# A change to a kernel

A Trainium2 kernel in raw Bass. Each change is traced through the code before it is run; then its result is given, and at the end why.

## The inputs

From the reference program:

~~~python
D_MODEL = 2048
BATCH = 1
SEQ = 256
DEPTH = 1
CHUNK = 64
N_META = 16
LEFT_PAD = CHUNK - N_META
Q_BLOCK = 128
MLA_HEADS = 16
Q_LORA = 512
KV_LORA = 512
QK_NOPE = 128
QK_ROPE = 64
V_HEAD = 128
MLA_WIDTH = MLA_HEADS * V_HEAD
MLA_SCALE = (QK_NOPE + QK_ROPE) ** -0.5
RET_HEADS = 8
RET_DK = 256
RET_DV = 256
RET_WIDTH = RET_HEADS * RET_DV
ROPE_BASE = 10000.0
IN_SIZES = (Q_LORA, KV_LORA, QK_ROPE, RET_HEADS * RET_DK, RET_HEADS * RET_DK, RET_WIDTH, RET_WIDTH, D_MODEL, D_MODEL)
IN_WIDTH = sum(IN_SIZES)
N_GROUPS = 4
EXPERTS_PER_GROUP = 8
N_EXPERTS = N_GROUPS * EXPERTS_PER_GROUP
TOP_K = 2
D_FF_EXPERT = 512
MOE_BLOCK = 128
ALPHA = (2.0 * DEPTH) ** 0.25
BETA = (8.0 * DEPTH) ** -0.25
LN_EPS = 1e-5
kernel_name = 'hybrid_mla_retention_hmoe_deepnorm'
_drawn_inputs = setup_inputs
def setup_inputs(seed: int = 0) -> dict:
    key = jax.random.key(seed)
    ks = jax.random.split(key, 24)
    f32 = jnp.float32
    def nrm(k, shape, scale):
        return jax.random.normal(k, shape, f32) * scale
    return {
        'x': nrm(ks[0], (BATCH, SEQ, D_MODEL), 1.0),
        'meta': nrm(ks[1], (N_META, D_MODEL), 1.0),
        'ln_in_g': 1.0 + nrm(ks[2], (D_MODEL,), 0.02),
        'ln_in_b': nrm(ks[3], (D_MODEL,), 0.02),
        'w_in': nrm(ks[4], (DEPTH, D_MODEL, IN_WIDTH), D_MODEL ** -0.5),
        'w_uq': nrm(ks[5], (DEPTH, Q_LORA, MLA_HEADS * (QK_NOPE + QK_ROPE)), Q_LORA ** -0.5),
        'w_ukv': nrm(ks[6], (DEPTH, KV_LORA, MLA_HEADS * (QK_NOPE + V_HEAD)), KV_LORA ** -0.5),
        'cq_g': 1.0 + nrm(ks[7], (DEPTH, Q_LORA), 0.02),
        'ckv_g': 1.0 + nrm(ks[8], (DEPTH, KV_LORA), 0.02),
        'ret_gn_g': 1.0 + nrm(ks[9], (DEPTH, RET_WIDTH), 0.02),
        'w_pa': nrm(ks[10], (DEPTH, MLA_WIDTH, D_MODEL), BETA * MLA_WIDTH ** -0.5),
        'w_pb': nrm(ks[11], (DEPTH, RET_WIDTH, D_MODEL), BETA * RET_WIDTH ** -0.5),
        'w_out': nrm(ks[12], (DEPTH, D_MODEL, D_MODEL), BETA * D_MODEL ** -0.5),
        'ln1_g': 1.0 + nrm(ks[13], (DEPTH, D_MODEL), 0.02),
        'ln1_b': nrm(ks[14], (DEPTH, D_MODEL), 0.02),
        'w_group': nrm(ks[15], (DEPTH, D_MODEL, N_GROUPS), D_MODEL ** -0.5),
        'b_group': nrm(ks[16], (DEPTH, N_GROUPS), 0.01),
        'w_expert': nrm(ks[17], (DEPTH, D_MODEL, N_EXPERTS), D_MODEL ** -0.5),
        'b_expert': nrm(ks[18], (DEPTH, N_EXPERTS), 0.01),
        'w1': nrm(ks[19], (DEPTH, N_EXPERTS, D_MODEL, D_FF_EXPERT), D_MODEL ** -0.5),
        'w3': nrm(ks[20], (DEPTH, N_EXPERTS, D_MODEL, D_FF_EXPERT), D_MODEL ** -0.5),
        'w2': nrm(ks[21], (DEPTH, N_EXPERTS, D_FF_EXPERT, D_MODEL), BETA * D_FF_EXPERT ** -0.5),
        'ln2_g': 1.0 + nrm(ks[22], (DEPTH, D_MODEL), 0.02),
        'ln2_b': nrm(ks[23], (DEPTH, D_MODEL), 0.02),
    }
def setup_inputs(seed=0):
    import zlib
    import numpy as np
    out = dict(_drawn_inputs(seed))
    spreads = {}
    factors = {'w_uq': 2.671,
     'cq_g': 8.0,
     'ckv_g': 8.0,
     'ret_gn_g': 32.166,
     'b_expert': 16.603,
     'ln2_g': 22.495,
     'ln2_b': 22.981,
     'b_group': 40.806}
    for name, (base, spread) in spreads.items():
        noise = np.random.default_rng([zlib.crc32(name.encode()), seed]).standard_normal(out[name].shape)
        drawn = base * np.exp(spread * noise) if base else spread * noise
        out[name] = __import__('jax').numpy.asarray(drawn.astype(out[name].dtype))
    for name, factor in factors.items():
        out[name] = (out[name] * factor).astype(out[name].dtype)
    return out
~~~

## The kernel

This version passes the check below. Parts that the changes do not touch are left out, as marked.

~~~python
from contextlib import ExitStack
import concourse.bass as bass
from concourse import mybir
F32 = mybir.dt.float32
F32R = mybir.dt.float32r
I32 = mybir.dt.int32
U32 = mybir.dt.uint32
ALU = mybir.AluOpType
ACT = mybir.ActivationFunctionType
AXX = mybir.AxisListType.X
P = 128
D_MODEL = 2048
KD = D_MODEL // P
N_META = 16
SEQ = 256
TT = SEQ // P
LT = N_META + SEQ
X0, X1 = N_META, N_META + P
EPS = 1e-5
ALPHA = 2.0 ** 0.25
# ... lines 21 to 26 left out
RET_PAIRS = H_RET // 2
# ... lines 28 to 38 left out
U = 2048
RING1 = 4
# ... lines 41 to 45 left out
N_KV = N_KR + 1
N_Q = N_KV + MLA_PAIRS
N_GA = N_Q + MLA_PAIRS
N_PA = N_GA + 16
N_RET = N_PA + 16
N_GB = N_RET + 16 * RET_PAIRS
N_OUT = N_GB + 32
# ... lines 53 to 56 left out
class Chain:
    def __init__(self, eng, sem):
        self.eng, self.sem, self.count, self.shift = eng, sem, 0, 0
    def after(self, ins):
        ins.then_inc(self.sem, 1)
        self.count += 1
        self.eng.wait_ge(self.sem, self.count + self.shift)
# ... lines 64 to 68 left out
def moe_trunk(nc, ins, out):
# ... lines 70 to 72 left out
    def place(name, shape, at, dtype=F32):
        size = 4
        for s in shape[1:]:
            size *= s
        assert base + at + size <= end, (name, base + at + size, end)
        return nc.alloc_sbuf_tensor_at(name, shape, dtype, offset=base + at)
    def sem(name):
        return ctx.enter_context(nc.semaphore(name))
    with ctx:
        raw1 = place("raw1", [P, RING1, U], 0)
        wl = place("wl", [P, RING1, U], 0, F32R)
        wh = place("wh", [P, RING1, U], 65536, F32R)
        hth = place("hth", [P, KD, LT], 98304, F32R)
        htl = place("htl", [P, KD, LT], 115712, F32R)
        oth = place("oth", [P, KD, SEQ], 133120, F32R)
# ... lines 88 to 90 left out
        mrg = place("mrg", [P, TT, D_MODEL], 165888)
# ... lines 92 to 129 left out
        onat = place("onat", [P, 2, TT, DK], R0 + 15360)
        obt = place("obt", [P, 2, SEQ], R0 + 19456)
        K0 = 204800
# ... lines 133 to 148 stand in the diff
        mv = place("mv", [P, 3, 2], K0 + 6848)
        var = place("var", [P, 4], K0 + 6880)
        rstd = place("rstd", [P, 4], K0 + 6912)
        half = place("half", [P, 4], K0 + 6944)
        gst = place("gst", [P, TT, 6], K0 + 6976)
# ... lines 154 to 160 stand in the diff
        s_msk = sem("s_msk")
        s_raw = [sem(f"s_raw{i}") for i in range(RING1)]
        s_wh = sem("s_wh")
        s_wl = sem("s_wl")
        s_wused = sem("s_wused")
# ... lines 166 to 177 left out
        s_cn = sem("s_cn")
        s_ch = sem("s_ch")
        s_cl = sem("s_cl")
# ... lines 181 to 187 stand in the diff
        s_vc = sem("s_vc")
        s_rotd = sem("s_rotd")
        s_qr = sem("s_qr")
# ... lines 191 to 214 left out
        w_in, w_uq, w_ukv = ins["w_in"][0], ins["w_uq"][0], ins["w_ukv"][0]
        w_pa, w_pb, w_out = ins["w_pa"][0], ins["w_pb"][0], ins["w_out"][0]
        def rows(w, u, c0, width=512):
            return w[512 * u:512 * (u + 1), bass.ds(c0, width)].rearrange("(k p) n -> p k n", p=P)
# ... lines 219 to 225 stand in the diff
                  (gng[:, :], ins["ret_gn_g"])]
        N_CONST = len(CONSTS)
        XR = (10, 22)
# ... lines 229 to 235 left out
        xh1 = place("xh1", [P, TT, KD, P], 98304, F32R)
        xl1 = place("xl1", [P, TT, KD, P], 114688, F32R)
        xg = place("xg", [P, 2, KD, 2, 2 * SLOTS], 131072, F32R)
# ... lines 239 to 277 left out
        before = place("before", [P, P], K0 + 3072)
# ... lines 279 to 281 left out
        nxf = place("nxf", [1, 4], K0 + 5664)
        nxi = place("nxi", [1, 4], K0 + 5696, I32)
        tokm = place("tokm", [P, TT], K0 + 5152)
# ... lines 285 to 290 stand in the diff
        s_h1 = sem("s_h1")
        s_ws = sem("s_ws")
# ... lines 293 to 299 stand in the diff
        s_xl1 = sem("s_xl1")
        s_lg = sem("s_lg")
        s_r1 = sem("s_r1")
# ... lines 303 to 354 left out
        FIRST_BANK = (7, 6, 5, 4, 3, 2, 7, 6)
        G_FIRST = (8, 9, 10, 11, 16, 18, 20, 22)
        def sync_experts(sp):
            def load(turn, x, src):
                n = 24 * turn + x if isinstance(turn, int) else None
                if n is not None and n < RING2:
                    if n < 4:
                        sp.wait_ge(s_ob, 2 * RET_PAIRS + 1)
                    else:
                        sp.wait_ge(s_wused, N_UNITS)
                else:
                    if n == RING2:
                        sp.wait_ge(s_h1, TT)
                        sp.wait_ge(s_lg, 1)
                        sp.dma_start(ln2g[:, :], ins["ln2_g"].broadcast_to([P, D_MODEL])).then_inc(s_ln2, 16)
# ... lines 370 to 393 left out
            sp.wait_ge(s_nx, 1)
# ... lines 395 to 398 left out
            sp.wait_ge(s_all, 1)
            for t in range(TT):
                for r in range(2):
                    sp.dma_start(yrow[:, t, r, :], yscr[SEQ * r + P * t:SEQ * r + P * (t + 1), :]).then_inc(s_y[2 * t + r], 16)
            sp.dma_start(ln2b[:, :], ins["ln2_b"].broadcast_to([P, D_MODEL])).then_inc(s_ln2b, 16)
            rows_out = out[0].rearrange("(t p) d -> p t d", p=P)
            for i in range(2 * TT):
                sp.wait_ge(s_fin, i + 1)
                t, c = i // 2, slice(D_MODEL // 2 * (i % 2), D_MODEL // 2 * (i % 2 + 1))
                sp.dma_start(rows_out[:, t, c], acc[:, t, c]).then_inc(s_res, 16)
            sp.wait_ge(s_res, 16 * 2 * TT)
# ... lines 410 to 444 left out
        def scalar_experts(act):
            def hi(turn, x):
# ... lines 447 to 449 left out
                if isinstance(turn, int) and 24 * turn + x < HELD:
                    act.wait_ge(s_wused, N_UNITS)
                else:
                    done(act, turn, x - HELD)
                nc.scalar.activation(wh2[:, x % HELD, :], raw2[:, slot2(x), :], ACT.Copy).then_inc(s_wh2, 1)
            def gathered(g, par, q, bank=None):
                act.wait_ge(s_gt, 8 * g + q + 1)
                nc.scalar.activation(xg[:, par, 2 * q:2 * q + 2, :, :],
                                     ps[:, bank or 7 - q % 2, :].rearrange("p (k a c) -> p k a c", k=2, a=2),
                                     ACT.Copy).then_inc(s_xg, 1)
            def copy_up(turn, x, j, v):
                done(act, turn, x)
                need(act, s_hm, j)
                nc.scalar.activation(ab[:, v, :], ps[:, v, :], ACT.Copy).then_inc((s_ac, s_bc)[v], 1)
# ... lines 464 to 466 left out
            def outputs(turn, x, j, par, before_):
                done(act, turn, x)
                need(act, s_scat[par], 16 * before_)
                nc.scalar.activation(yall[0:SLOTS, par, :].rearrange("p (b c) -> p b c", b=4), ps[0:SLOTS, 2:6, :],
                                     ACT.Copy, scale=wsc[0:SLOTS, par:par + 1]).then_inc(s_yc, 1)
# ... lines 472 to 515 left out
            for t in range(TT):
                act.wait_ge(s_h1, t + 1)
                nc.scalar.activation(xh1[:, t, :, :], mrg[:, t, :].rearrange("q (p k) -> q k p", k=KD),
                                     ACT.Copy).then_inc(s_xh1, 1)
# ... lines 520 to 530 left out
            nc.scalar.activation(yrow[:, 0, 0, :], acc[:, 0, :], ACT.Identity, accum_out=mv[:, 0, 0:1]).then_inc(s_sum, 1)
            act.wait_ge(s_mean, 1)
            nc.scalar.activation(yrow[:, 0, 1, :], acc[:, 0, :], ACT.Square, bias=negmu[:, 0:1],
                                 accum_out=mv[:, 0, 1:2]).then_inc(s_sq2, 1)
        def vector_experts(dve, own):
# ... lines 536 to 538 left out
            nc.vector.tensor_scalar_add(var[:, 0:2], mv[:, 0:2, 1], EPS).then_inc(s_var, 1)
# ... lines 540 to 547 left out
            def stream(t):
                nc.vector.scalar_tensor_tensor(mrg[:, t, :], mrg[:, t, :], rstd[:, t:t + 1], ln1b[:, :], ALU.mult,
                                               ALU.add).then_inc(s_h1, 1)
# ... lines 551 to 715 left out
            def collect(t, r):
# ... lines 717 to 720 left out
                else:
                    nc.vector.tensor_tensor(acc[:, t, :], acc[:, t, :], yrow[:, t, r, :], ALU.add).then_inc(s_acc, 1)
            def normal(t, c):
                h = slice(D_MODEL // 2 * c, D_MODEL // 2 * (c + 1))
                nc.vector.scalar_tensor_tensor(acc[:, t, h], acc[:, t, h], rstd[:, t:t + 1], ln2b[:, h], ALU.mult,
                                               ALU.add).then_inc(s_fin, 1)
# ... lines 727 to 730 left out
            nc.vector.tensor_scalar_mul(negmu[:, 0:1], mv[:, 0, 0:1], -1.0 / D_MODEL).then_inc(s_mean, 1)
# ... lines 732 to 740 left out
            nc.vector.tensor_scalar(var[:, 0:1], mv[:, 0, 1:2], 1.0 / D_MODEL, EPS, ALU.mult, ALU.add).then_inc(s_var, 1)
# ... lines 742 to 754 left out
        def tensor_experts(pe, turn_stream, logits):
# ... lines 756 to 767 left out
            def gather(g, q, *waits):
# ... lines 769 to 772 left out
                bank = ps[:, 7 - q % 2, :].rearrange("p (k a h s) -> p k a h s", k=2, a=2, h=2)
# ... lines 774 to 780 left out
            def first_gather(q, h):
                bank = ps[:, FIRST_BANK[q], :].rearrange("p (k a h s) -> p k a h s", k=2, a=2, h=2)
# ... lines 783 to 789 left out
            def unit(turn, x, pairs_, start, stop):
# ... lines 791 to 796 left out
                for i, (o, s, c) in enumerate(pairs_):
                    st, sp_ = (start and (i == 0 or not one)), (stop and (i == 3 or not one))
                    if raw:
                        m = nc.tensor.matmul(o, s.bitcast(F32), raw2[:, slot2(x), c:c + 512], start=st, stop=sp_,
                                             skip_group_check=True)
                    else:
                        nc.tensor.matmul(o, s, wh2[:, x % HELD, c:c + 512], start=st, stop=False, skip_group_check=True)
                        m = nc.tensor.matmul(o, s, wl2[:, slot2(x), c:c + 512], start=False, stop=sp_,
                                             skip_group_check=True)
# ... lines 806 to 811 left out
            def mix(turn, j, a, *waits):
# ... lines 813 to 822 left out
                for t in range(TT):
                    m = nc.tensor.matmul(ps[:, 7, 0:2], pd[:, t, a, :], wdc[:, t, a, :], start=t == 0, stop=t == 1,
                                         skip_group_check=True)
                m.then_inc(s_hm, 1)
            def pair(turn, par, first=False, early=False):
                for x in body(first):
# ... lines 829 to 844 left out
                    if early and k == 8:
                        pe.wait_ge(s_mxr, 1)
                        nc.tensor.transpose(ps[0:1, 5, 0:P], rs[:, 18:19], ident[:, :]).then_inc(s_mxt, 1)
# ... lines 848 to 910 left out
        def more_loads(n):
            split = {N_KR: 1, **{N_Q + g: 2 for g in range(MLA_PAIRS)}}
            return sum(m for x, m in split.items() if x <= n and x % RING1 == n % RING1)
        @block.sync
        def _(sp):
            def load(n, turn, dst, src):
                need(sp, s_wused, n - RING1 + 1 + 4 * turn if n >= RING1 or not isinstance(turn, int) or turn else 0)
                sp.dma_start(dst, src).then_inc(s_raw[n % RING1], 16)
            def job(n, turn, w, c0):
                for u in range(4):
                    load(n + u, turn, unit_view(raw1, (n + u) % RING1), rows(w, u, c0))
            sp.dma_start(xme[:, :], ins["meta"]).then_inc(s_x[TT], 16)
# ... lines 923 to 928 stand in the diff
            kr_src = w_in[:, C_KR:C_KR + ROPE].rearrange("(k p) n -> p k n", p=P)
            sp.dma_start(kr_dst[:, :, 0:ROPE], kr_src).then_inc(s_raw[N_KR % RING1], 16)
            sp.dma_start(kr_dst[:, :, ROPE:2 * ROPE], kr_src).then_inc(s_raw[N_KR % RING1], 16)
            for g in range(MLA_PAIRS):
                load(N_KV + g, 0, unit_view(raw1, (N_KV + g) % RING1), rows(w_ukv, 0, 512 * g))
            for g in range(MLA_PAIRS):
                n = N_Q + g
                sp.wait_ge(s_wused, n - RING1 + 1)
                dst = unit_view(raw1, n % RING1, 384)
                src = rows(w_uq, 0, 384 * g, 384)
                head = NOPE + ROPE
                for to, at, width in ((0, 0, head), (head + ROPE, head, NOPE), (head, head + NOPE, ROPE)):
                    sp.dma_start(dst[:, :, to:to + width], src[:, :, at:at + width]).then_inc(s_raw[n % RING1], 16)
            with sp.Fori(1, 4 + 1) as i:
                job(N_GA, i - 1, w_in, C_GA + 512 * i - 512)
            with sp.Fori(1, 4 + 1) as i:
                job(N_PA, i - 1, w_pa, 512 * i - 512)
            sp.wait_ge(s_oa, H_MLA + 1)
            sp.dma_start(decay[:, :, :], ins["decay"]).then_inc(s_dec, 16)
            sp.dma_start(decay_m[:, :, :], ins["decay_m"]).then_inc(s_dec, 16)
            with sp.Fori(1, RET_PAIRS + 1) as i:
                for j, c in enumerate((C_RK, C_RQ, C_RV, C_RG)):
                    job(N_RET + 4 * j, 4 * (i - 1), w_in, c + 512 * i - 512)
# ... lines 952 to 959 stand in the diff
            def hi(n, turn=0):
                landed = 16 * (n // RING1 + 1 + turn + more_loads(n))
                act.wait_ge(s_raw[n % RING1], landed)
                need(act, s_wused, n - RING1 + 1 + 4 * turn if n >= RING1 else 0)
                c = 4 * unit_width(n)
                nc.scalar.activation(wh[:, n % RING1, 0:c], raw1[:, n % RING1, 0:c], ACT.Copy).then_inc(s_wh, 1)
            def affine(b):
                act.wait_ge(s_tr, b + 1)
                need(act, s_hl, b - 3)
                nc.scalar.activation(ht_tmp[:, b % 4, :], ps[:, b % 4, 0:LT], ACT.Identity, bias=lnb[:, b:b + 1],
                                     scale=lng[:, b:b + 1]).then_inc(s_hv, 1)
            def latents(j, last):
                act.wait_ge(s_wused, last + 1)
# ... lines 973 to 978 left out
            def latent_hi(j, count):
                act.wait_ge(s_cn, KR * count)
                nc.scalar.activation((cqh, ckh)[j][:, :, :], csq[:, j, :, :], ACT.Copy).then_inc(s_ch, 1)
            def key_copy(g):
                act.wait_ge(s_wused, N_KV + g + 1)
                b = 4 * (g % 2)
                nc.scalar.activation(kn[:, 2 * g:2 * g + 2, :], ps[:, b:b + 2, 0:LT], ACT.Copy).then_inc(s_kc, 1)
            def query_copy(g):
                act.wait_ge(s_wused, N_Q + g + 1)
                b = 2 * (g % 4)
                nc.scalar.activation(qro[:, 2 * g + 1, :], ps[:, b + 1, 0:SEQ], ACT.Copy).then_inc(s_qc, 1)
                nc.scalar.activation(qn[:, 2 * g:2 * g + 2, :], ps[:, b, :].rearrange("p (a q) -> p a q", a=2),
                                     ACT.Copy).then_inc(s_qc, 1)
            def softmax(h):
                act.wait_ge(s_mx, h + 1)
                need(act, s_pt, h - 1)
                for t, (c0, c1) in enumerate(((0, KT0), (KT0, KT0 + KT1))):
# ... lines 996 to 999 left out
            def transposed(h):
                act.wait_ge(s_pt, h + 1)
                need(act, s_pv, h - 1)
                nc.scalar.activation(pt[:, h % 2, :], ps[:, 4 + h % 2, 0:3 * P], ACT.Copy)
                nc.scalar.activation(ptm[:, h % 2, :], ps[0:N_META, 6 + h % 2, SEQ:2 * SEQ],
                                     ACT.Copy).then_inc(s_ptc, 1)
            def sigmoid_a(c):
                act.wait_ge(s_wused, N_GA + 4 * (c + 1))
# ... lines 1008 to 1013 stand in the diff
                    hi(b // 4)
            for n in range(N_GA):
# ... lines 1016 to 1021 left out
                if n == N_KV:
                    act.wait_ge(s_wused, N_KR + 1)
                    nc.scalar.activation(krt[:, :], ps[:, 4, 0:LT], ACT.Copy).then_inc(s_krc, 1)
# ... lines 1025 to 1030 left out
                if n < 2:
                    for b in range(4 * n + 8, 4 * n + 12):
                        affine(b)
# ... lines 1034 to 1040 stand in the diff
                    latent_hi(0, 2)
            for i in range(H_MLA + 2):
                if i == 0:
# ... lines 1044 to 1053 left out
            def values(g, x):
                act.wait_ge(s_task, 10 * g + x + 1)
                if x < 2:
                    nc.scalar.activation(vn[:, x, :], ps[:, 6 + x, :], ACT.Copy).then_inc(s_vn, 1)
                else:
                    nc.scalar.activation(vnm[:, :], ps[0:N_META, 6, :], ACT.Copy).then_inc(s_vn, 1)
            def ret_gate(g):
                act.wait_ge(s_wused, N_RET + 16 * (g + 1))
                nc.scalar.activation(sil[:, :, :], ps[:, 0:2, :], ACT.Sigmoid).then_inc(s_sig, 1)
            def retention(turn, first=False):
                for k in range(16):
                    hi(N_RET + k + 2, 4 * turn)
                    if k == 12:
                        act.wait_ge(s_wused, N_RET + 12 + 16 * turn)
                        act.wait_ge(s_rqr, turn + 1)
                        nc.scalar.activation(vt[:, :, :], ps[:, 2:6, 0:LT], ACT.Copy).then_inc(s_vt, 1)
# ... lines 1070 to 1073 left out
            def gates(turn, first=False):
                for k in range(8):
# ... lines 1076 to 1078 left out
                    hi(N_GB + k + 2, 2 * turn)
                    if k == 4:
                        act.wait_ge(s_wused, N_GB + 4 + 8 * turn)
# ... lines 1082 to 1084 left out
            with act.Fori(1, RET_PAIRS) as i:
                retention(i)
            gates(0, first=True)
            with act.Fori(1, 4) as i:
                gates(i)
# ... lines 1090 to 1108 stand in the diff
        @block.vector
        def _(dve):
            own = Chain(dve, s_dve)
            def lo(n, turn=0):
                dve.wait_ge(s_wh, n + 1 + 4 * turn)
                c = 4 * unit_width(n)
                nc.vector.tensor_tensor(wl[:, n % RING1, 0:c], raw1[:, n % RING1, 0:c],
                                        wh[:, n % RING1, 0:c].bitcast(F32), ALU.subtract).then_inc(s_wl, 1)
            nc.vector.memset(half[:, :], -0.5).then_inc(s_half, 1)
            for c, s in enumerate((s_oa, s_ob, s_g, s_m)):
# ... lines 1119 to 1121 left out
            def moments(t, r, x):
# ... lines 1123 to 1127 left out
                nc.vector.tensor_scalar_add(var[0:r, t:t + 1], mv[0:r, t, 1:2], EPS).then_inc(s_var, 1)
# ... lines 1129 to 1138 left out
            def split_input(b):
                dve.wait_ge(s_hv, b + 1)
                nc.vector.tensor_scalar_mul(hth[:, b, :], ht_tmp[:, b % 4, :], 1.0).then_inc(s_hh, 1)
                dve.wait_ge(s_hh, b + 1)
                nc.vector.tensor_tensor(htl[:, b, :], ht_tmp[:, b % 4, :], hth[:, b, :].bitcast(F32),
                                        ALU.subtract).then_inc(s_hl, 1)
# ... lines 1145 to 1148 left out
            def mean_square(j, count):
                dve.wait_ge(s_ss, count)
                nc.vector.tensor_scalar(crs[:, j, :], ps[:, SS_BANK[j], 0:LT], 1.0 / RANK, EPS, ALU.mult,
                                        ALU.add).then_inc(s_sv, 1)
# ... lines 1153 to 1158 left out
            def latent_lo(j, count):
                dve.wait_ge(s_ch, count)
                h, l = ((cqh, cql), (ckh, ckl))[j]
                nc.vector.tensor_tensor(l[:, :, :], csq[:, j, :, :], h[:, :, :].bitcast(F32),
                                        ALU.subtract).then_inc(s_cl, 1)
            def rotary_key():
# ... lines 1165 to 1167 left out
                nc.vector.tensor_tensor(kr[:, :], krt[:, :], krt2[:, :], ALU.add).then_inc(s_kr, 1)
            def value_copy(g):
                dve.wait_ge(s_wused, N_KV + g + 1)
# ... lines 1171 to 1173 left out
            def rotary_queries(g):
# ... lines 1175 to 1179 left out
                nc.vector.tensor_tensor(dst, dst, raw, ALU.add).then_inc(s_qr, 1)
# ... lines 1181 to 1193 left out
            def store_head(h):
# ... lines 1195 to 1197 left out
                nc.vector.tensor_tensor(otl[:, h, :], src, oth[:, h, :].bitcast(F32), ALU.subtract).then_inc(s_oa, 1)
            def merge_a(c):
                dve.wait_ge(s_wused, N_PA + 4 * (c + 1))
# ... lines 1201 to 1203 left out
            for n in range(N_GA):
# ... lines 1205 to 1212 left out
                    rotary_queries(n - N_Q - 2)
                lo(n + 2)
                if n < 2:
# ... lines 1216 to 1224 stand in the diff
                    latent_lo(1, 1)
                if n == N_KV:
                    scale_latents(0, 2)
# ... lines 1228 to 1244 left out
            def merge_b(turn):
                dve.wait_ge(s_wused, N_GB + 8 * (turn + 1))
                dst = mrg[:, :, bass.ds(512 * turn, 512)]
                own.after(nc.vector.tensor_tensor(gtmp[:, :, :], ps[:, 2:4, :], gate[:, :, :], ALU.mult))
                nc.vector.tensor_tensor(dst, dst, gtmp[:, :, :], ALU.add).then_inc(s_m, 1)
# ... lines 1250 to 1257 left out
            def rope(dst, banks, width, c0, done):
# ... lines 1259 to 1267 left out
                nc.vector.tensor_tensor(dst[:, :, 1, :], dst[:, :, 1, :], tb, ALU.add).then_inc(done, 1)
# ... lines 1269 to 1300 left out
            def store_retained(g, a):
# ... lines 1302 to 1309 left out
                nc.vector.tensor_tensor(otl[:, blk, :], obt[:, :, :], oth[:, blk, :].bitcast(F32),
                                        ALU.subtract).then_inc(s_ob, 1)
# ... lines 1312 to 1326 left out
            def retention(turn, first=False):
                for k in range(16):
# ... lines 1329 to 1331 left out
                    if k == 4:
                        dve.wait_ge(s_wused, N_RET + 4 + 16 * turn)
# ... lines 1334 to 1338 left out
                    if k == 8:
                        dve.wait_ge(s_wused, N_RET + 8 + 16 * turn)
# ... lines 1341 to 1344 left out
            with dve.Fori(1, RET_PAIRS) as i:
# ... lines 1346 to 1349 left out
            with dve.Fori(1, 4) as i:
                own.enter(1, i - 1)
                gates(i)
                own.leave(3)
            for b in range(KD):
# ... lines 1355 to 1368 stand in the diff
                dve.wait_ge(s_c2, 16 * 12)
                for c, v in ((1, b1t), (0, g1t)):
                    own.after(nc.vector.tensor_tensor(gwr[:, :, :], wr[:, :, :],
                                                      v[:, :].unsqueeze(2).broadcast_to([P, KD, G]), ALU.mult))
                    m = nc.vector.tensor_reduce(wsum[:, c, :], gwr[:, :, :].rearrange("p k n -> p n k"), AXX, ALU.add)
                    if c:
                        own.after(m)
# ... lines 1376 to 1381 stand in the diff
                    router_sums()
                if k == 6:
                    dve.wait_ge(s_wsp, 1)
                    nc.vector.tensor_copy(wsumb[:, :, :], ps[:, 7, 0:2 * (N_GROUPS + N_EXP)].rearrange(
                        "p (a n) -> p a n", a=2)).then_inc(s_wsc, 1)
            copy_out(3)
            vector_experts(dve, own)
        @block.gpsimd
        def _(pool):
# ... lines 1391 to 1393 left out
            def inverse_roots(count, c0, c1):
                pool.wait_ge(s_var, count)
                nc.gpsimd.tensor_tensor(rstd[:, c0:c1], var[:, c0:c1], half[:, c0:c1], ALU.pow).then_inc(s_rstd, 1)
# ... lines 1397 to 1407 left out
        def _(pe):
            def t_unit(n, turn, u, banks, c0=0, width=LT):
# ... lines 1410 to 1418 left out
                m.then_inc(s_wused, 1)
            def n_unit(n, turn, u, bank, srcs, c0, between=None):
                sh, sl = srcs
                need(pe, s_wl, n + 1 + 4 * turn)
                for k in range(4):
                    if k and between:
                        between(4 * u + k - 1)
                    for t in range(TT):
                        c = c0 + P * t
                        for j, (s, w) in enumerate(((sh, wh), (sh, wl), (sl, wh))):
                            m = nc.tensor.matmul(ps[:, bank + t, :], s[:, 4 * u + k, c:c + P],
                                                 w[:, n % RING1, 512 * k:512 * (k + 1)],
                                                 start=u == 0 and k == 0 and j == 0,
                                                 stop=u == 3 and k == 3 and j == 2, skip_group_check=True)
                m.then_inc(s_wused, 1)
            def turn_input(b):
                need(pe, s_hv, b - 3)
                nc.tensor.transpose(ps[:, b % 4, 0:X0], xme[:, P * b:P * (b + 1)], ident[0:N_META, 0:N_META])
                for t in range(TT):
                    m = nc.tensor.transpose(ps[:, b % 4, X0 + P * t:X0 + P * (t + 1)],
                                            xin[:, t, P * b:P * (b + 1)], ident[:, :])
                m.then_inc(s_tr, 1)
            def square_sums(j, count):
                pe.wait_ge(s_lat, count)
                for b in range(KR):
                    m = nc.tensor.matmul(ps[:, SS_BANK[j], 0:LT], ones[:, :], csq[:, j, b, :],
# ... lines 1445 to 1454 stand in the diff
                    for b in range(4 * u + 8, 4 * u + 12):
                        turn_input(b)
# ... lines 1457 to 1461 left out
            for k in range(KD):
                for j, (w, s) in enumerate(((wh, hth), (wh, htl), (wl, hth))):
                    m = nc.tensor.matmul(ps[:, 4, 0:LT], w[:, N_KR % RING1, P * k:P * (k + 1)], s[:, k, :],
                                         start=k == 0 and j == 0, stop=k == KD - 1 and j == 2)
            m.then_inc(s_wused, 1)
# ... lines 1467 to 1481 left out
            def values(g):
                n, bank = N_KV + g, 4 * (g % 2) + 2
# ... lines 1484 to 1487 left out
                for r, b, col, c, opens in ((P, 0, 0, X0, True), (P, 0, 2 * VH, X1, False), (N_META, 1, 0, 0, True)):
                    for k in range(4):
                        for j, (s, w) in enumerate(((ckh, w4[0]), (ckh, w4[1]), (ckl, w4[0]))):
                            m = nc.tensor.matmul(ps[0:r, bank + b, col:col + 2 * VH], s[:, k, c:c + r],
                                                 w[:, k, :, NOPE:NOPE + VH],
                                                 start=opens and k == 0 and j == 0, stop=k == 3 and j == 2,
                                                 skip_group_check=True)
                m.then_inc(s_wused, 1)
            def queries(g):
                n, bank = N_Q + g, 2 * (g % 4)
# ... lines 1498 to 1504 left out
                for b, col, opens, part in ((0, 0, True, 0), (0, SEQ, False, 2), (1, 0, True, 1)):
                    for k in range(4):
                        c = 384 * k + P * part
                        for j, (w, s) in enumerate(((wh, cqh), (wh, cql), (wl, cqh))):
                            m = nc.tensor.matmul(ps[:, bank + b, col:col + SEQ], w[:, n % RING1, c:c + P], s[:, k, X0:LT],
                                                 start=opens and k == 0 and j == 0, stop=k == 3 and j == 2,
                                                 skip_group_check=True)
                m.then_inc(s_wused, 1)
            def rotate(g):
                pe.wait_ge(s_qc, 2 * g + 1)
                nc.tensor.matmul(ps[:, 2 * (g % 4) + 1, SEQ:2 * SEQ], rot[:, :], qro[:, 2 * g + 1, :], start=True,
                                 stop=True, skip_group_check=True).then_inc(s_rotd, 1)
# ... lines 1517 to 1542 left out
            def weigh(h):
# ... lines 1544 to 1549 left out
                nc.tensor.matmul(o[:, P:SEQ], vx[:, 1, v], pt[:, h % 2, SEQ:3 * P], start=False, stop=True,
                                 skip_group_check=True).then_inc(s_pv, 1)
# ... lines 1552 to 1608 left out
            def ret_values(g, x):
                r, c0, bank = ((P, X0, 6), (P, X1, 7), (N_META, 0, 6))[x]
# ... lines 1611 to 1637 left out
            def retain(g, a):
                pe.wait_ge(s_std, 3 * g + 3)
                v = slice(DK * a, DK * (a + 1))
                for t in range(TT):
                    o = ps[:, 6 + a, DK * t:DK * (t + 1)]
                    nc.tensor.matmul(o, stm[:, a, P * t:P * (t + 1)], vnm[:, v], start=True, stop=False,
                                     skip_group_check=True)
                    m = nc.tensor.matmul(o, st[:, a, P * t:P * (t + 1)], vn[:, 0, v], start=False, stop=t == 0,
                                         skip_group_check=True)
                m = nc.tensor.matmul(o, st[:, a, 2 * P:3 * P], vn[:, 1, v], start=False, stop=True,
                                     skip_group_check=True)
# ... lines 1649 to 1688 left out
            with pe.Fori(1, RET_PAIRS) as i:
                retention(i)
            gates(0, first=True)
            with pe.Fori(1, 4) as i:
                gates(i)
            pe.wait_ge(s_m, 9)
            for b in range(KD):
                need(pe, s_mtl, b - 7)
                for t in range(TT):
                    m = nc.tensor.transpose(ps[:, b % 8, P * t:P * (t + 1)], mrg[:, t, P * b:P * (b + 1)],
# ... lines 1699 to 1708 stand in the diff
                                                mrg[:, t, 512 * j + P * b:512 * j + P * (b + 1)], ident[:, :])
                m.then_inc(s_yt, 1)
            def logits(j):
                pe.wait_ge(s_ytc, j + 1)
                for t in range(TT):
                    for b in range(4 * j, 4 * j + 4):
                        m = nc.tensor.matmul(ps[:, t, 0:N_GROUPS + N_EXP], yt[:, b, P * t:P * (t + 1)], gwr[:, b, :],
                                             start=b == 0, stop=b == KD - 1, skip_group_check=True)
                if j == 3:
                    m.then_inc(s_lg, 1)
            for j in range(4):
                bank = 2 * j
# ... lines 1721 to 1741 stand in the diff
                        pe.wait_ge(s_ws, 1)
                        nc.tensor.matmul(ps[:, 7, 0:2 * (N_GROUPS + N_EXP)], ones[:, :],
                                         wsum[:, :, :].rearrange("p a n -> p (a n)"), start=True,
                                         stop=True).then_inc(s_wsp, 1)
            tensor_experts(pe, turn_stream, logits)
_INS = ['x', 'meta', 'ln_in_g', 'ln_in_b', 'w_in', 'w_uq', 'w_ukv', 'cq_g', 'ckv_g', 'ret_gn_g', 'w_pa', 'w_pb',
        'w_out', 'ln1_g', 'ln1_b', 'w_group', 'b_group', 'w_expert', 'b_expert', 'w1', 'w3', 'w2', 'ln2_g', 'ln2_b']
# ... lines 1749 to 1806 left out
~~~

## The check

Each version is built for the chip and then run in the instruction-level simulator with its race detector on. The run must end, and the outputs must be finite and agree with the reference within bounds. A version can fail by a data race, a semaphore race, a deadlock, NaN or inf, wrong values, a read of memory that it has not written, or a refusal by the build. The simulator fills memory that was never written with NaN and refuses most reads of bytes that still belong to an earlier tile.

## Change 1, to the kernel above

~~~diff
--- before.py
+++ after.py
@@ -133,16 +133,14 @@
         ident = place("ident", [P, P], K0)
         rot = place("rot", [P, P], K0 + 512)
         ones = place("ones", [P, P], K0 + 1024)
-        alh = place("alh", [P, P], K0 + 1536, F32R)
-        all_ = place("all_", [P, P], K0 + 2048, F32R)
         cos_b = place("cos_b", [P, LT], K0 + 2560)
         sin_b = place("sin_b", [P, LT], K0 + 3648)
         kr = place("kr", [P, LT], K0 + 4736)
         rowmask = place("rowmask", [1, P], K0 + 5824)
         rowmask_r = place("rowmask_r", [1, P], K0 + 5824, F32R)
         ones_r = place("ones_r", [1, 64], 203904, F32R)
-        lng = place("lng", [P, KD], K0 + 6336)
-        lnb = place("lnb", [P, KD], K0 + 6400)
+        lngb = place("lngb", [P, 2, KD], K0 + 6336)
+        lng, lnb = lngb[:, 0, :], lngb[:, 1, :]
         cg = place("cg", [P, 2, KR], K0 + 6464)
         gng = place("gng", [P, KD], K0 + 6496)
         bst = place("bst", [P, 3, 4, 6], K0 + 6560)
@@ -154,7 +152,11 @@
         gmv = place("gmv", [P, 2, TT, 2], K0 + 7040)
         marks = place("marks", [P, 8], K0 + 7808)
         gap = place("gap", [P, 1], K0 + 7072 + 512)
-        alf = place("alf", [P, P], K0 + 7072)
+        grow = place("grow", [2 * KD, P], K0 + 7072)
+        nmu0 = place("nmu0", [P, TT], K0 + 7776)
+        rs0 = place("rs0", [P, TT], K0 + 7840)
+        xr = place("xr", [P, TT, D_MODEL], 98304)
+        gr = place("gr", [P, 2, D_MODEL], 114688)
         ps = ctx.enter_context(nc.psum_tensor("ps", [P, 8, 512], F32))
         s_const = sem("s_const")
         s_x = [sem(f"s_x{t}") for t in range(TT + 1)]
@@ -181,7 +183,11 @@
         s_krc = sem("s_krc")
         s_krot = sem("s_krot")
         s_kr = sem("s_kr")
-        s_alh = sem("s_alh")
+        s_gt0 = sem("s_gt0")
+        s_gc0 = sem("s_gc0")
+        s_gst = sem("s_gst")
+        s_rd = sem("s_rd")
+        s_rx = [sem(f"s_rx{j}") for j in range(4)]
         s_dve = sem("s_dve")
         s_qc = sem("s_qc")
         s_kc = sem("s_kc")
@@ -219,7 +225,7 @@
         def unit_view(t, slot, width=512):
             return t[:, slot, 0:4 * width].rearrange("p (k n) -> p k n", k=4)
         CONSTS = [(ident[:, :], ins["ident"]), (lng[:, :], ins["ln_in_g"]),
-                  (lnb[:, :], ins["ln_in_b"]), (alf[:, :], ins["alf"]), (ones[:, :], ins["ones"]),
+                  (lnb[:, :], ins["ln_in_b"]), (ones[:, :], ins["ones"]),
                   (cg[:, 0, :], ins["cq_g"]), (cg[:, 1, :], ins["ckv_g"]),
                   (rot[:, :], ins["rot"]), (cos_a[:, :], ins["cos_a"]), (sin_a[:, :], ins["sin_a"]),
                   (rowmask[:, :], ins["rowmask"]), (cos_b[:, :], ins["cos_b"]), (sin_b[:, :], ins["sin_b"]),
@@ -285,6 +291,7 @@
         beyond = place("beyond", [P, 1], K0 + 5184)
         dest = place("dest", [P, 2], K0 + 5216, U32)
         wsc = place("wsc", [P, 2], K0 + 5248)
+        gscr = nc.dram_tensor("gscr", (2, D_MODEL), F32).ap()
         yscr = nc.dram_tensor("yscr", (SCRATCH_ROWS, D_MODEL), F32).ap()
         s_c2 = sem("s_c2")
         s_tok = sem("s_tok")
@@ -293,7 +300,6 @@
         s_wsp = sem("s_wsp")
         s_wsc = sem("s_wsc")
         s_co = sem("s_co")
-        s_co1 = sem("s_co1")
         s_yt = sem("s_yt")
         s_ytc = sem("s_ytc")
         s_xh1 = sem("s_xh1")
@@ -923,6 +929,8 @@
             for t in range(TT):
                 sp.dma_start(xin[:, t, :], ins["x"][0, P * t:P * (t + 1), :]).then_inc(s_x[t], 16)
             job(N_CKV, 0, w_in, C_CKV)
+            sp.wait_ge(s_gc0, 1)
+            sp.dma_start(gscr.rearrange("a (k p) -> (a k) p", p=P), grow[:, :]).then_inc(s_gst, 16)
             job(N_CQ, 0, w_in, C_CQ)
             need(sp, s_wused, N_KR - RING1 + 1)
             kr_dst = raw1[:, N_KR % RING1, :].rearrange("p (k n) -> p k n", k=KD)
@@ -952,8 +960,14 @@
             with sp.Fori(1, 4 + 1) as i:
                 job(N_GB, 2 * (i - 1), w_in, C_GB + 512 * i - 512)
                 job(N_GB + 4, 2 * (i - 1), w_pb, 512 * i - 512)
-            with sp.Fori(1, 4 + 1) as i:
-                job(N_OUT, i - 1, w_out, 512 * i - 512)
+            sp.wait_ge(s_wused, N_GB + 28)
+            sp.wait_ge(s_gst, 16)
+            for j in range(4):
+                c = slice(512 * j, 512 * (j + 1))
+                sp.dma_start(xr[:, :, c], ins["x"][0, :, c].rearrange("(t p) n -> p t n", p=P)).then_inc(s_rx[j], 16)
+                for v in range(2):
+                    sp.dma_start(gr[:, v, c], gscr[v:v + 1, c].broadcast_to([P, 512])).then_inc(s_rx[j], 16)
+                job(N_OUT, j, w_out, 512 * j)
             sync_experts(sp)
         @block.scalar
         def _(act):
@@ -1008,6 +1022,8 @@
                 b = 2 * (c % 2)
                 nc.scalar.activation(mrg[:, :, 512 * c:512 * (c + 1)], ps[:, b:b + 2, :], ACT.Sigmoid).then_inc(s_g, 1)
             act.wait_ge(s_const, 16 * N_CONST)
+            act.wait_ge(s_gt0, 1)
+            nc.scalar.activation(grow[:, :], ps[0:2 * KD, 7, 0:P], ACT.Copy).then_inc(s_gc0, 1)
             for b in range(8):
                 affine(b)
                 if b in (3, 7):
@@ -1034,7 +1050,6 @@
                 if n == 2:
                     nc.scalar.activation(rowmask_r[:, :], rowmask[:, :], ACT.Copy)
                     nc.scalar.activation(ones_r[0:1, 0:64], ones[0:1, 0:64], ACT.Copy).then_inc(s_msk, 1)
-                    nc.scalar.activation(alh[:, :], alf[:, :], ACT.Copy).then_inc(s_alh, 1)
                 if n == N_CQ + 2:
                     latent_hi(1, 1)
                 if n == N_KV + 1:
@@ -1090,19 +1105,14 @@
             for b in range(KD):
                 act.wait_ge(s_mt, b + 1)
                 nc.scalar.activation(oth[:, b, :], ps[:, b % 8, 0:SEQ], ACT.Copy).then_inc(s_mth, 1)
-            def copy_out(j):
-                act.wait_ge(s_wused, N_OUT + 4 * (j + 1))
-                nc.scalar.activation(mrg[:, 1, 512 * j:512 * (j + 1)], ps[:, 2 * j + 1, :], ACT.Copy).then_inc(s_co1, 1)
             def turned(j):
                 act.wait_ge(s_yt, j + 1)
+                act.wait_ge(s_rd, 4)
                 nc.scalar.activation(yt[:, 4 * j:4 * j + 4, :],
                                      ps[:, 2 * j:2 * j + 2, :].rearrange("p b (k q) -> p (b k) q", k=2),
                                      ACT.Copy).then_inc(s_ytc, 1)
             for k in range(14):
                 hi(N_OUT + k + 2)
-                if k in (5, 9, 13):
-                    copy_out(k // 4 - 1)
-            copy_out(3)
             for j in range(4):
                 turned(j)
             scalar_experts(act)
@@ -1216,9 +1226,8 @@
                     for b in range(4 * n + 8, 4 * n + 12):
                         split_input(b)
                 if n == 2:
-                    dve.wait_ge(s_alh, 1)
-                    nc.vector.tensor_tensor(all_[:, :], alf[:, :], alh[:, :].bitcast(F32),
-                                            ALU.subtract).then_inc(s_alh, 1)
+                    nc.vector.tensor_copy(rs0[:, :], rstd[:, 0:TT])
+                    nc.vector.tensor_scalar_mul(nmu0[:, :], mv[:, 0:TT, 0], -1.0)
                 if n == N_CQ + 1:
                     scale_latents(1, 1)
                 if n == N_CQ + 2:
@@ -1355,14 +1364,27 @@
                 dve.wait_ge(s_mth, b + 1)
                 nc.vector.tensor_tensor(otl[:, b, :], ps[:, b % 8, 0:SEQ], oth[:, b, :].bitcast(F32),
                                         ALU.subtract).then_inc(s_mtl, 1)
+            def residual(j):
+                dve.wait_ge(s_rx[j], 48)
+                c = slice(512 * j, 512 * (j + 1))
+                for t in range(TT):
+                    s = nc.vector.scalar_tensor_tensor(xr[:, t, c], xr[:, t, c], nmu0[:, t:t + 1], gr[:, 0, c], ALU.add,
+                                                       ALU.mult)
+                own.after(s)
+                for t in range(TT):
+                    s = nc.vector.scalar_tensor_tensor(xr[:, t, c], xr[:, t, c], rs0[:, t:t + 1], gr[:, 1, c], ALU.mult,
+                                                       ALU.add)
+                s.then_inc(s_rd, 1)
+                dve.wait_ge(s_rd, j + 1)
             def copy_out(j):
                 dve.wait_ge(s_wused, N_OUT + 4 * (j + 1))
-                nc.vector.tensor_copy(mrg[:, 0, 512 * j:512 * (j + 1)], ps[:, 2 * j, :]).then_inc(s_co, 1)
-                dve.wait_ge(s_co, j + 1)
+                c = slice(512 * j, 512 * (j + 1))
                 for t in range(TT):
-                    if t == 1:
-                        dve.wait_ge(s_co1, j + 1)
-                    s = nc.vector.bn_stats(bst[:, t, j, :], mrg[:, t, 512 * j:512 * (j + 1)])
+                    nc.vector.scalar_tensor_tensor(mrg[:, t, c], xr[:, t, c], ALPHA, ps[:, 2 * j + t, :], ALU.mult,
+                                                   ALU.add).then_inc(s_co, 1)
+                for t in range(TT):
+                    dve.wait_ge(s_co, 2 * j + t + 1)
+                    s = nc.vector.bn_stats(bst[:, t, j, :], mrg[:, t, c])
                 own.after(s)
             def router_sums():
                 G = N_GROUPS + N_EXP
@@ -1376,6 +1398,8 @@
                 m.then_inc(s_ws, 1)
             for k in range(14):
                 lo(N_OUT + k + 2)
+                if k % 4 == 1:
+                    residual(k // 4)
                 if k % 4 == 0 and k:
                     copy_out(k // 4 - 1)
                 if k == 2:
@@ -1445,10 +1469,14 @@
                                          start=b == 0, stop=b == KR - 1)
                 m.then_inc(s_ss, 1)
             pe.wait_ge(s_const, 16 * N_CONST)
+            nc.tensor.transpose(ps[0:2 * KD, 7, 0:P], lngb[:, :, :].rearrange("p a k -> p (a k)"),
+                                ident[:, :]).then_inc(s_gt0, 1)
             pe.wait_ge(s_xn, 3)
             for b in range(8):
                 turn_input(b)
             for u in range(4):
+                if u == 0:
+                    pe.wait_ge(s_gc0, 1)
                 pe.wait_ge(s_hl, 4 * u + 4)
                 t_unit(N_CKV + u, 0, u, [(4 + b, 0, True) for b in range(4)])
                 if u < 2:
@@ -1699,10 +1727,8 @@
                                             ident[:, :])
                 m.then_inc(s_mt, 1)
             pe.wait_ge(s_mtl, KD)
-            pe.wait_ge(s_alh, 2)
             def turn_stream(j):
-                pe.wait_ge(s_co, j + 1)
-                pe.wait_ge(s_co1, j + 1)
+                pe.wait_ge(s_co, 2 * j + 2)
                 for t in range(TT):
                     for b in range(4):
                         m = nc.tensor.transpose(ps[:, 2 * j + b // 2, SEQ * (b % 2) + P * t:SEQ * (b % 2) + P * (t + 1)],
@@ -1721,21 +1747,14 @@
                 if j == 3:
                     pe.wait_ge(s_wsc, 1)
                 for u in range(4):
-                    if u == 0:
-                        for t in range(TT):
-                            c = X0 + P * t
-                            for q in range(4):
-                                for x, (s, w) in enumerate(((hth, alh), (hth, all_), (htl, alh))):
-                                    nc.tensor.matmul(ps[:, bank + t, P * q:P * (q + 1)], s[:, 4 * j + q, c:c + P],
-                                                     w[:, :], start=q == 0 and x == 0, stop=False,
-                                                     skip_group_check=True)
                     n = N_OUT + 4 * j + u
                     pe.wait_ge(s_wl, n + 1)
                     for k in range(4):
                         for t in range(TT):
                             for s, w in ((oth, wh), (oth, wl), (otl, wh)):
                                 m = nc.tensor.matmul(ps[:, bank + t, :], s[:, 4 * u + k, P * t:P * (t + 1)],
-                                                     w[:, n % RING1, 512 * k:512 * (k + 1)], start=False,
+                                                     w[:, n % RING1, 512 * k:512 * (k + 1)],
+                                                     start=u == 0 and k == 0 and s is oth and w is wh,
                                                      stop=u == 3 and k == 3, skip_group_check=True)
                     m.then_inc(s_wused, 1)
                     if j == 1 and u == 0:
~~~

### Trace

1. The diff in order.
- Placement: `alh`, `all_` and `alf` go. `lngb` [P,2,16] goes at K0+6336, with `lng` and `lnb` as views.
- `grow` [32,128] goes at K0+7072, `nmu0` at K0+7776, `rs0` at K0+7840, `xr` at 98304 and `gr` at 114688.
- Semaphores: `s_alh` and `s_co1` go; `s_gt0`, `s_gc0`, `s_gst`, `s_rd` and four `s_rx` come.
- CONSTS loses `alf`; DRAM `gscr` is added.
- SP: a `grow` store after `job(N_CKV...)`; the N_OUT loop is unrolled with `xr` and `gr` loads.
- ACT: a `grow` copy out of bank 7; `copy_out` is removed; `turned` waits for `s_rd`.
- DVE: `rs0` and `nmu0` saved at n == 2; `residual` is new; `copy_out` adds the residual to PSUM.
- PE: a transpose into bank 7, a wait for `s_gc0`, new `s_co` counts, and no alpha matmuls, with `start` moved.

2. Small placements. `lngb` takes 128 bytes, K0+6336 to 6464, where `cg` begins. `grow` takes 512 bytes, K0+7072 to 7584, where `gap` begins. `nmu0` is 7776 to 7784, `marks` 7808 to 7840, and `rs0` 7840 to 7848. Nothing printed collides. The top is 204800+7848 = 212648 above `base`; the limit is about 208 KiB. The definitions of `base` and `end` are left out, but the growth past `marks` is 8 bytes.

3. Does the gain row reach `gscr` in the right order? `lng[:, b:b+1]` scales feature block b, so `lngb[p,a,k]` is feature 128k+p. The transpose of [128,32] with `ident` gives row (a k), column p, in `ps[0:32,7,0:128]`. The store view `"a (k p) -> (a k) p"` puts that at `gscr[a,128k+p]`. The loads of `gr[:, v, c]` read row v, columns c, which is feature order.

4. Bank 7 at the start. PE waits for `s_const`, transposes, and increments `s_gt0`; ACT waits for both and copies to `grow` with `s_gc0`. The `turn_input` calls for b 0 to 7 use banks 0 to 3. The first `t_unit` uses banks 4 to 7, and `pe.wait_ge(s_gc0, 1)` stands before it at u == 0. The Trainium skill says two engines in one bank and quadrant at once are an error; this wait keeps them apart.

5. Does SP stall in a cycle at `sp.wait_ge(s_gc0, 1)`? Before it SP has issued `xme`, both `x` tiles and four CKV loads. `s_gc0` needs CONSTS and one transpose, which PE issues before its `s_xn` wait. The printed SP code issues no constants ahead of the x loads, and the constants' issuing line is left out. Neither ACT nor PE needs CQ data to get there, so SP is released.

6. What lives under `xr` and `gr`? `xr` is 98304 to 114688 and `gr` 114688 to 131072, over `hth` and `htl`, which run to 133120. Their last readers are PE matmuls. In turn 3 of gates, units N_GB+24 to 27 use `w_in` and 28 to 31 use `w_pb`. `sp.wait_ge(s_wused, N_GB + 28)` is met after unit N_GB+27 completes, and matmuls complete in program order per the Trainium skill. The remaining PB units project the retained outputs, for which `store_retained` fills `oth`, at 133120 and above. With the alpha matmuls gone, no printed N_OUT reader of `hth` remains.

7. The DMA counts. For each j, one `xr` and two `gr` transfers give 48 on `s_rx[j]`, and `residual` waits for 48, the full sum. `s_gst` at 16 precedes the reads of `gscr`, which the Trainium skill demands between dependent DMAs.

8. Could the interleave of SP and DVE deadlock? `residual(0)` at k = 1 needs only N_GB+28. `residual(1)` at k = 5 follows `lo(N_OUT+7)`, whose weight load is issued after the `xr` loads of j = 1. `residual(3)` at k = 13 follows `lo(N_OUT+15)`, likewise. `copy_out(0)` at k = 4 waits for unit N_OUT+3, whose split is done by then. `copy_out(3)` comes after the loop. No engine waits on its own later work.

9. Are `rs0` and `nmu0` right? By n == 2 DVE has passed `s_hv` waits in `split_input`. Those depend on transposes after `s_xn`, hence on normalised inputs; the exact normalising lines are left out. `rstd` columns 0 and 1 and the `mv` means belong to the two x tiles, since `xme` uses index TT. Their own results carry no semaphore, but many later DVE increments and waits, such as `own.after` in `merge_b`, precede `residual(0)`.

10. Arithmetic: the first op gives (x - mean)*g, with `own.after` on the second t; DVE is strict FIFO, so that covers the first t. The second op multiplies by rstd and adds b, then `s_rd` is waited for. `copy_out` computes `xr*ALPHA + ps`, the old alpha-diagonal sum. The one PSUM input is legal for VectorE, and the SBUF pairs start in the same quadrant.

11. PE accumulation without the seed. `start=u == 0 and k == 0 and s is oth and w is wh` holds once per t, on a full 512-column write of bank 2j+t. Later matmuls accumulate. Bank 7 also carries `wsum` at j == 1, but j == 3 waits for `s_wsc`, so the order is kept.

12. `s_co` now counts 2 per j: `copy_out(0)` reaches 2, `copy_out(1)` 4, the last 8. PE waits for 2, 4, 6, 8, and `bn_stats` for 2j+t+1. PE therefore does not reuse banks 2j and 2j+1 before both reads are done. No printed line still uses `s_co1`.

13. Does `yt` land on live residual bytes? Its placement is left out. `act.wait_ge(s_rd, 4)` closes any overlap with `gr`, last read by `residual(3)`. It would not cover `xr`, whose columns 1536 to 2047 are read by `copy_out(3)`, while `turned(1)` needs only `s_co` at 4. `xh1` occupies the `xr` range and is written after `s_h1`, with no printed wait for the logits that read `yt`. That makes `yt` sharing those bytes unlikely; no printed line shows a fault.

14. Reuse by `xh1` and `xl1`: `xh1` waits for `s_h1`, incremented by DVE after the `copy_out` chain that waited on `s_co`. Reads of `xr` are done by then. The `gr` reads were closed earlier by `s_rd`.

15. No fault follows from the printed lines. The riskiest access is the `xr`/`gr` load over `hth`/`htl`, closed by `sp.wait_ge(s_wused, N_GB + 28)`. What remains open is the hidden place of `yt` and of small late tiles near K0+7776. The forecast is a pass.

Verdict before the run: it passes the check (chance of passing: 81 in 100).

### Result

The version passed the check. It also gave the right result on a Trainium2 chip.

## Why change 1 passed

A near version failed with a data race:

~~~text
RaceCondition: Single-core race (core 0)
WRITE(yt_128) without proper synchronization with prior op READ(gr_121) which is DVE instruction #650, but this WRITE is only synchronized with DVE instructions through #648.
Prior Instruction I-4511 : DVE TensorScalarPtr out=[dt.float32@xr_120_set+3584:[[4096, 128], [1, 512]]] in=[dt.float32@xr_120_set+3584:[[4096, 128], [1, 512]], dt.float32@nmu0_118_set+1:[[2, 128], [1, 1]], dt.float32@gr_121_set+1536:[[4096, 128], [1, 512]]] op0=AluOpType.add reverse0=False op1=AluOpType.mult reverse1=False apply_transpose=False is_tensor_scalar_addr=False is_scalar_tensor_tensor=True is_tensor_tensor_scan=False negate_second_output=False  update:S[s_dve]++1
[cut]
~~~

From that version to this one:

~~~diff
--- before.py
+++ after.py
@@ -187,4 +187,5 @@
         s_gc0 = sem("s_gc0")
         s_gst = sem("s_gst")
+        s_rd = sem("s_rd")
         s_rx = [sem(f"s_rx{j}") for j in range(4)]
         s_dve = sem("s_dve")
@@ -1107,4 +1108,5 @@
             def turned(j):
                 act.wait_ge(s_yt, j + 1)
+                act.wait_ge(s_rd, 4)
                 nc.scalar.activation(yt[:, 4 * j:4 * j + 4, :],
                                      ps[:, 2 * j:2 * j + 2, :].rearrange("p b (k q) -> p (b k) q", k=2),
@@ -1373,5 +1375,6 @@
                     s = nc.vector.scalar_tensor_tensor(xr[:, t, c], xr[:, t, c], rs0[:, t:t + 1], gr[:, 1, c], ALU.mult,
                                                        ALU.add)
-                own.after(s)
+                s.then_inc(s_rd, 1)
+                dve.wait_ge(s_rd, j + 1)
             def copy_out(j):
                 dve.wait_ge(s_wused, N_OUT + 4 * (j + 1))
~~~

The fragile place is `turned(j)` on ACT. It writes `yt`, and the message shows that those bytes overlap `gr`: `WRITE(yt_128)` against `READ(gr_121)`. The `yt` placement itself is left out.

In the near version `residual` ended with `own.after(s)`, which signals only `s_dve`; no printed ACT line waits for that. `turned(0)` needs `s_yt` at 1, which PE gives in `turn_stream(0)` after `s_co` reaches 2. `turn_stream` is handed to `tensor_experts`, which PE reaches only after all N_OUT units, and the last of those waits on `s_wl` for `lo(N_OUT+15)`. `residual(3)` runs just after that `lo` on DVE, at k == 13, so nothing on this path covers it. The operand `gr_121_set+1536` with `nmu0_118_set+1` is its first operation for t == 1: j == 3, column 1536. DVE instruction #650 could still be reading, since the write was ordered only through #648.

The passing version ends `residual` with `s.then_inc(s_rd, 1)`, and `act.wait_ge(s_rd, 4)` stands before every `yt` write, so all four `residual` calls have finished with `gr`. It makes no cycle: ACT has issued every `hi` in its k loop before `turned`, so `lo(N_OUT+15)` ahead of `residual(3)` can proceed. The deciding rule, that a write must be synchronized with another engine's prior read of the same bytes, comes from the message; the ordering itself is in the code. The chip run also gave the right result.

The trace in hindsight. The forecast was right, and step 13 decided it: `act.wait_ge(s_rd, 4)` closes any overlap with `gr`. Step 8 has one false phrase: "needs only N_GB+28". The loads behind `residual(0)` also stand after `sp.wait_ge(s_gst, 16)`, though this adds no cycle. Step 13 has another: "`turned(1)` needs only `s_co` at 4". Its write also waits for `s_rd` at 4, and PE issues `turn_stream(1)` only after all N_OUT units; neither of these orders it after `copy_out(3)`.

The near version's message settles the open place of `yt` as far as `gr`: they do overlap. Step 13's doubt about `xr` rested on left-out placement and a guess ("unlikely"); the passing run reported no such race. Steps 2, 5 and 9 also rested on left-out lines (`base` and `end`, the constants' issue, the normalising code); the passing run showed no fault there.

To carry over. When a change parks new data in bytes that another engine later overwrites under a different name, check that the writer waits on a semaphore raised after the last read of that data, not on one raised before it.
